# A change to a kernel

A Trainium2 kernel in Tile. Each change is traced through the code before it is run; then its result is given, and at the end why.

## The inputs

From the reference program:

~~~python
D_MODEL = 1024
BATCH = 1
SEQ = 256
DEPTH = 2
PLE_DIM = 256
MIX_WIDTH = 256
N_BRANCH = 4
S5_WIDTH = MIX_WIDTH
S5_GROUP = 16
S5_GROUPS = S5_WIDTH // S5_GROUP
S5_STATE = 64
MLA_HEADS = 4
MLA_NOPE = 64
MLA_ROPE = 32
MLA_V = 64
MLA_Q_LORA = 192
MLA_KV_LORA = 128
Q_BLOCK = 128
HG_HEADS = 4
HG_K = 64
HG_V = 64
HG_CHUNK = 16
RET_HEADS = 4
RET_K = 64
RET_V = 64
RET_CHUNK = 64
D_FF = 3584
N_EXPERTS = 8
TOP_K = 2
D_FF_EXPERT = 3584
MOE_BLOCK = 128
N_DENSE = (DEPTH + 1) // 2
N_MOE = DEPTH // 2
ROPE_BASE = 10000.0
EPS = 1e-5
NEG_INF = -1e30
ALPHA = (2 * DEPTH) ** 0.25
BETA = (8 * DEPTH) ** -0.25
IN_SPLITS = (S5_WIDTH, MLA_Q_LORA, MLA_KV_LORA, MLA_ROPE,
             HG_HEADS * HG_K, HG_HEADS * HG_K, HG_HEADS * HG_V, HG_HEADS * HG_V,
             RET_HEADS * RET_K, RET_HEADS * RET_K, RET_HEADS * RET_V, RET_HEADS * RET_V,
             N_BRANCH * D_MODEL)
D_IN = sum(IN_SPLITS)
kernel_name = 'hybrid_gated_s5_mla_hgrn2_retnet_deepnorm'
~~~

The reference program's inputs, by name, type and shape:

~~~text
x: float32 [1, 256, 1024]
p: float32 [2, 1, 256, 256]
positions: int32 [1, 256]
w_in: float32 [2, 1024, 6752]
s5_a_re: float32 [2, 16, 64]
s5_a_im: float32 [2, 16, 64]
s5_log_dt: float32 [2, 16]
s5_b_re: float32 [2, 16, 64, 16]
s5_b_im: float32 [2, 16, 64, 16]
s5_c_re: float32 [2, 16, 16, 64]
s5_c_im: float32 [2, 16, 16, 64]
s5_d: float32 [2, 256]
s5_w_glu: float32 [2, 256, 256]
mla_q_norm: float32 [2, 192]
mla_kv_norm: float32 [2, 128]
mla_w_uq: float32 [2, 192, 384]
mla_w_ukv: float32 [2, 128, 512]
hg_lb_raw: float32 [2, 256]
hg_norm: float32 [2, 256]
ret_gn_g: float32 [2, 256]
ret_gn_b: float32 [2, 256]
w_branch: float32 [2, 4, 256, 1024]
w_o: float32 [2, 1024, 1024]
ln1_g: float32 [2, 1024]
ln1_b: float32 [2, 1024]
ff_w_gate: float32 [1, 1024, 3584]
ff_w_up: float32 [1, 1024, 3584]
ff_w_down: float32 [1, 3584, 1024]
moe_router: float32 [1, 1024, 8]
moe_w_gate: float32 [1, 8, 1024, 3584]
moe_w_up: float32 [1, 8, 1024, 3584]
moe_w_down: float32 [1, 8, 3584, 1024]
ple_w_gate: float32 [2, 1024, 1024]
ple_w_proj: float32 [2, 256, 1024]
ln2_g: float32 [2, 1024]
ln2_b: float32 [2, 1024]
~~~

## The kernel

This version passes the check below. Parts that the changes do not touch are left out, as marked.

~~~python
import math
from contextlib import ExitStack
import numpy as np
import concourse.bass as bass
import concourse.tile as tile
from concourse import mybir
from concourse._compat import with_exitstack
F32 = mybir.dt.float32
F32R = mybir.dt.float32r
I32 = mybir.dt.int32
U8 = mybir.dt.uint8
AF = mybir.ActivationFunctionType
OP = mybir.AluOpType
PSUM = bass.MemoryType.PSUM
AX = mybir.AxisListType
P = 128
T = 256
NT = 2
D = 1024
KD = D // P
DEPTH = 2
DIN = 6752
FF = 3584
NE = 8
EPS = 1e-5
ALPHA = (2 * DEPTH) ** 0.25
MAGIC = 12582912.0
C_E = 0
C_L = C_E + 224
C_IOTA = C_L + 128
C_LOW = C_IOTA + 128
C_MIX = C_LOW + 64
C_FRQ = C_MIX
C_M64 = C_FRQ + 48
C_M16 = C_M64 + 2
C_ATT = C_M16 + 2
C_D = C_ATT + 256
C_DOFF = C_D + 512
C_N = C_DOFF + 512
# ... lines 40 to 66 left out
def split_const(x, bits, n):
    out = []
    for _ in range(n - 1):
        e = math.floor(math.log2(abs(x)))
        u = 2.0 ** (e - bits + 1)
        v = math.floor(x / u) * u
        out.append(v)
        x -= v
    return out + [float(np.float32(x))]
TWO_PI = split_const(2 * math.pi, 8, 4)
@with_exitstack
def tile_trunk(ctx, tc, x, p, positions, w_in, s5_a_re, s5_a_im, s5_log_dt, s5_b_re, s5_b_im, s5_c_re, s5_c_im,
# ... lines 79 to 83 left out
    V, G_, S, PE = nc.vector, nc.gpsimd, nc.scalar, nc.tensor
    def dr(t, off, ap):
        return bass.AP(tensor=t.tensor, offset=t.offset + off, ap=ap)
    const = ctx.enter_context(tc.tile_pool(name="const", bufs=1))
    wp = ctx.enter_context(tc.tile_pool(name="wp", bufs=1))
    act = ctx.enter_context(tc.tile_pool(name="act", bufs=1))
    sm = ctx.enter_context(tc.tile_pool(name="sm", bufs=4))
    drp = ctx.enter_context(tc.tile_pool(name="drp", bufs=1, space=bass.MemoryType.DRAM))
    ph = {}
    ps = ctx.enter_context(tc.tile_pool(name="ps", bufs=1, space=PSUM))
    def dump(name, ap):
        if dbg and name in dbg:
            nc.sync.dma_start(dbg[name], ap)
    def mm_bank(name):
        return ps.tile([P, 512], F32, tag="mm", bufs=4, name=name)
    def ax_bank(name):
        return ps.tile([P, 512], F32, tag="ax", bufs=4, name=name)
    def tmp(name, shape=None):
        return ph["tmp"].tile(shape or [P, 512], F32, tag="t2", bufs=ph["t2"], name=name)
    class Stream:
        def __init__(self):
            self.blocks, self.loaded, self.raws = [], 0, {}
            self.pieces, self.split, self.used, self.parts = [], 0, 0, {}
            self.free = [(wp, "raw", RAW_BUFS)] * RAW_BUFS
            self.pair = [(wp, None, HL_BUFS)] * HL_BUFS
            self.eng, self.on_pool = V, 0
        def add(self, key, src, cuts):
            b = len(self.blocks)
            self.blocks.append(src)
            for n, c in enumerate(cuts):
                self.pieces.append((key + (n,), b, c, n == len(cuts) - 1))
        def load(self, cuts=1):
            b = self.loaded
            if b < len(self.blocks):
                src = self.blocks[b]
                slot = self.free.pop(0)
                raw = slot[0].tile([P, src.shape[1], src.shape[2]], F32, tag=slot[1], bufs=slot[2], name="raw")
                n = src.shape[1] // cuts
                for c in range(cuts):
                    nc.sync.dma_start(raw[:, c * n:(c + 1) * n, :], src[:, c * n:(c + 1) * n, :])
                self.raws[b] = raw, slot
                self.loaded += 1
        def start(self, n=None, cuts=1):
            for _ in range(len(self.free) if n is None else n):
                self.load(cuts)
        def grow(self, slots):
            self.free += slots
            self.start()
        def widen(self, slots):
            self.pair = [q for q in self.pair if q[0] is wp] + slots
        def ahead(self, upto):
            while self.split < min(upto, len(self.pieces)):
# ... lines 136 to 140 left out
                if slot[1]:
                    both = slot[0].tile([P, 2] + shape[1:], F32R, tag=slot[1], bufs=slot[2], name="wparts")
                    hi, lo = both[:, 0], both[:, 1]
                else:
                    hi, lo = (wp.tile(shape, F32R, tag=t, bufs=HL_BUFS, name="w" + t) for t in ("hi", "lo"))
# ... lines 146 to 151 left out
                if last:
                    self.free.append(self.raws.pop(b)[1])
                    self.load()
        def take(self, *key, further=True):
            assert self.pieces[self.used][0][:-1] == key, (self.pieces[self.used], key)
            self.ahead(self.used + (len(self.pair) if further else 1))
            r = self.parts.pop(self.used)
            self.used += 1
            return r
        def next(self):
            self.ahead(self.used + len(self.pair))
    RAW_BUFS, HL_BUFS, MORE_BUFS = 3, 3, 11
    T2, Y_BUFS = 12, 2
    ws = Stream()
    ALL = slice(None)
    def halves(n, per):
        return [(slice(r, r + per), ALL) for r in range(0, n, per)]
    side = []
    def start_side(gen):
        side.append([gen, 0])
        return side[-1]
    def pump():
        for s_ in list(side):
            s_[1] -= 1
            if s_[1] <= 0:
                step_side(s_)
    def step_side(s_):
        try:
            s_[1] = next(s_[0]) or 1
        except StopIteration:
            side.remove(s_)
    def drain_side(s_, what=""):
        n = 0
        while s_ in side:
            step_side(s_)
            n += 1
        if n and dbg is not None:
            print("drained", what, n)
    def mm3(o, ah, al, bh, bl, start, stop):
        PE.matmul(o, ah, bh, start=start, stop=False)
        PE.matmul(o, ah, bl, start=False, stop=False)
        PE.matmul(o, al, bh, start=False, stop=stop)
    def rows(t, r0, k, c0, n, ld):
        return dr(t, r0 * ld + c0, [[ld, P], [ld * P, k], [1, n]])
    x_mid = drp.tile([T, D], F32, name="x_mid")
    def load_x(i):
        t = act.tile([P, NT, D], F32, tag="x", bufs=1, name="xt")
        for tt in range(NT):
            nc.sync.dma_start(t[:, tt, :], (x[0] if i == 0 else x_mid)[tt * P:(tt + 1) * P, :])
        return t
    mix_pool = tc.tile_pool(name="mixc", bufs=1, side="right")
    mixc = mix_pool.__enter__()
    def small(name, n=16, dtype=F32):
        return mixc.tile([P, n], dtype, name=name)
    cst = const.tile([P, C_MIX], F32, name="cst")
    cmix = mixc.tile([P, C_N - C_MIX], F32, name="cmix")
    msk = mixc.tile([P, 7, P], U8, name="msk")
# ... lines 209 to 212 left out
    mhalf = const.tile([P, 8], F32, name="mhalf")
    cols = mixc.tile([P, P], F32, name="cols")
# ... lines 215 to 218 left out
    rsin = mixc.tile([P, NT, 48], F32, name="rsin")
    rcos = mixc.tile([P, NT, 48], F32, name="rcos")
# ... lines 221 to 223 left out
    pwr = mixc.tile([P, 16, 8], F32, name="pwr")
    pwi = mixc.tile([P, 16, 8], F32, name="pwi")
    rtc = mixc.tile([P, 16, 64], F32, name="rtc")
    rts = mixc.tile([P, 16, 64], F32, name="rts")
    def reduce_angle(r, ang, k):
        V.tensor_scalar(k, ang, 1.0 / (2 * math.pi), MAGIC, op0=OP.mult, op1=OP.add)
        V.tensor_scalar(k, k, -MAGIC, None, op0=OP.add)
        V.scalar_tensor_tensor(r, k, -TWO_PI[0], ang, op0=OP.mult, op1=OP.add)
        for c in TWO_PI[1:]:
            V.scalar_tensor_tensor(r, k, -c, r, op0=OP.mult, op1=OP.add)
        V.tensor_scalar(r, r, -3.1415925, 3.1415925, op0=OP.max, op1=OP.min)
    def cmul(eng, o, a, b, u, v):
        eng.tensor_tensor(u, a[0], b[0], op=OP.mult)
        eng.tensor_tensor(v, a[1], b[1], op=OP.mult)
        eng.tensor_tensor(o[0], u, v, op=OP.subtract)
        eng.tensor_tensor(u, a[0], b[1], op=OP.mult)
        eng.tensor_tensor(v, a[1], b[0], op=OP.mult)
        eng.tensor_tensor(o[1], u, v, op=OP.add)
    stg = mixc.tile([P, P], F32, name="stg")
    sst = mixc.tile([P, 32], F32, name="sst")
    posi = mixc.tile([P, NT], I32, name="posi")
# ... lines 245 to 257 left out
    def setup(ready, pad):
# ... lines 259 to 275 left out
        ang, angk, angr = (mixc.tile([P, NT, 48], F32, name=n) for n in ("ang", "angk", "angr"))
        for tt in range(NT):
# ... lines 278 to 296 left out
        S.activation(rcos, angr, AF.Sin, scale=0.5)
        S.activation(stab, thr, AF.Sin)
        S.activation(hh, thr, AF.Sin, scale=0.5)
# ... lines 300 to 313 left out
        V.tensor_scalar(ctab, hh, 1.0, None, op0=OP.add)
# ... lines 315 to 325 left out
        V.tensor_tensor(near, zc, z, op=OP.is_equal)
# ... lines 327 to 329 left out
        V.tensor_scalar(mag, em, 1.0, None, op0=OP.add)
# ... lines 331 to 368 left out
        sq = [mixc.tile([P, 16, 1], F32, name=n) for n in ("sqc", "sqs")]
# ... lines 370 to 379 left out
    def s5_setup(i, s5, pad, bank, turn):
# ... lines 381 to 400 left out
        for n, src in enumerate((s5_c_re, s5_c_im)):
# ... lines 402 to 407 left out
        s5v = [ph["tmp"].tile([P, 8, 4, 32], F32, tag="t4", bufs=ph["t4"], name=n) for n in ("s5vr", "s5vi")]
        w = ph["tmp"].tile([P, 8, 4, 32], F32, tag="t4", bufs=ph["t4"], name="s5w")
# ... lines 410 to 420 left out
        dec = mixc.tile([P, 8, 64], F32, tag="dec", bufs=1, name="dec")
# ... lines 422 to 435 left out
        vt = [mixc.tile([P, 8, P], F32, tag=n, bufs=1, name=n) for n in ("s5tr", "s5ti")]
# ... lines 437 to 453 left out
        s5q = [mixc.tile([P, 8, 4, 32], F32, tag=n, bufs=1, name=n) for n in ("s5qr", "s5qi")]
# ... lines 455 to 464 left out
        toep = mixc.tile([P, 8, 4, 32], F32, tag="s5to", bufs=1, name="toep")
        yield from turn()
        for b2 in range(2):
            tb = bank("tb")
            for b in range(2):
                bb = 2 * b2 + b
                PE.matmul(tb[:, 256 * b:256 * b + 256], cst[:, C_E + 32 * (3 - bb):C_E + 32 * (3 - bb) + P], kr,
                          start=True, stop=True)
            S.copy(toep[:, :, 2 * b2:2 * b2 + 2, :], tb.rearrange("p (b g c) -> p g b c", b=2, g=8))
        s5.update(q=s5q, vt=vt, toep=toep, dec=dec, c=rtc[:, gs, :], s=rts[:, gs, :], d=d_col(i))
    def split_out(hi, lo, src, scale=None):
        if scale is None:
            S.activation(hi, src, AF.Copy)
            V.tensor_sub(lo, src, hi.bitcast(F32))
        else:
            S.activation(hi, src, AF.Copy, scale=scale)
            V.scalar_tensor_tensor(lo, src, scale, hi.bitcast(F32), op0=OP.mult, op1=OP.subtract)
    def new_parts():
        return [act.tile([P, KD, T], F32R, tag=t, bufs=1, name=t) for t in ("xh", "xl")]
    def channel_parts(src, tt, hi, lo):
        tsl = slice(tt * P, tt * P + P)
        for h in range(2):
            tp = ax_bank("xtp")
            for k in range(4):
                PE.transpose(tp[:, k * P:(k + 1) * P], src[:, tt, (4 * h + k) * P:(4 * h + k + 1) * P], ident)
            split_out(hi[:, 4 * h:4 * h + 4, tsl], lo[:, 4 * h:4 * h + 4, tsl], tp.rearrange("p (k t) -> p k t", k=4))
    def rsqrt_eps(ap, scale, n):
        G_.tensor_scalar(ap, ap, scale, EPS, op0=OP.mult, op1=OP.add)
        G_.tensor_tensor(ap, ap, mhalf[:, 0:n], op=OP.pow)
    def row_stats(src, tt):
        st = sm.tile([P, 2, 6], F32, tag="st", name="st")
        for h in range(2):
            V.bn_stats(st[:, h, :], src[:, tt, 512 * h:512 * h + 512])
        mv = sm.tile([P, 2], F32, tag="mv", name="mv")
        V.bn_aggr(mv, st)
        rsqrt_eps(mv[:, 1:2], 1.0, 1)
        return mv
    def normalize(src, tt, mv, gb):
        for h in range(2):
            hs = slice(512 * h, 512 * h + 512)
            V.scalar_tensor_tensor(src[:, tt, hs], src[:, tt, hs], mv[:, 0:1], gb[0][h], op0=OP.subtract, op1=OP.mult)
            V.scalar_tensor_tensor(src[:, tt, hs], src[:, tt, hs], mv[:, 1:2], gb[1][h], op0=OP.mult, op1=OP.add)
    def gain_rows(g_d, b_d, i, slot):
        if slot:
            t = slot[0].tile([P, 2, D], F32, tag=slot[1], bufs=slot[2], name="gb")
            gb = [[t[:, n, 512 * h:512 * h + 512] for h in range(2)] for n in range(2)]
        else:
            t = [ph["more"][0].tile([P, 2, 512], F32, tag="ye", bufs=2, name="gb") for _ in range(2)]
            gb = [[q[:, h, :] for h in range(2)] for q in t]
        for n, src in enumerate((g_d, b_d)):
            for h in range(2):
                nc.sync.dma_start(gb[n][h], dr(src, i * D + 512 * h, [[0, P], [1, 512]]))
        return gb
    def proj_tok(hi, lo, key, n, name, pieces=4, by_tile=False):
        banks = [mm_bank(name) for _ in range(NT)]
        def products(q, tt, w):
            tsl = slice(tt * P, tt * P + P)
            for r in range(2):
                kk = 2 * q + r
                mm3(banks[tt][:, :n], hi[:, kk, tsl], lo[:, kk, tsl], w[0][:, r, :], w[1][:, r, :], kk == 0, kk == KD - 1)
        q0 = 0
        if by_tile:
            q0 = 3
            w = [ws.take(*key, q // 2, further=q == 0) for q in range(q0)]
            for tt in range(NT):
                for q in range(q0):
                    products(q, tt, w[q])
                pump()
        for q in range(q0, pieces):
            w = ws.take(*key, q // 2)
            for tt in range(NT):
                products(q, tt, w)
# ... lines 537 to 554 left out
    def y_turn(n):
        ph["turns"] += 1
        while ORDER.index(n) >= ph["branches"] + ph["y"]:
            yield 1
    def waiting(name):
        return ph["pool"].tile([P, 512], F32, tag="yw", bufs=2, name=name)
    def y_parts(name):
        pool, tag, n = (ph["pool"], "y", ph["y"]) if ph["y"] else (ph["tmp"], "t2", ph["t2"])
        return [pool.tile([P, 2, T], F32R, tag=tag + (q if ph["y"] else ""), bufs=n, name=name + q) for q in "hl"]
# ... lines 564 to 581 left out
        G_.tensor_tensor(zc_, zc_, zd, op=OP.subtract)
        dec = s5["dec"].rearrange("p g a -> p (g a)")
        wr, wi = tmp("wr"), tmp("wi")
        V.tensor_tensor_scan(wr, dec, za, 0.0, op0=OP.mult, op1=OP.add)
        yield 1
        V.tensor_tensor_scan(wi, dec, zc_, 0.0, op0=OP.mult, op1=OP.add)
# ... lines 588 to 610 left out
        V.tensor_scalar(y2, y2, 0.044715, 1.0, op0=OP.mult, op1=OP.add)
        V.tensor_mul(y2, y2, ya)
        S.activation(y2, y2, AF.Tanh, scale=math.sqrt(2.0 / math.pi))
        yield 1
        V.scalar_tensor_tensor(ya, y2, 1.0, ya, op0=OP.add, op1=OP.mult)
# ... lines 616 to 633 left out
        S.activation(sg, zps, AF.Tanh, scale=0.5)
# ... lines 635 to 640 left out
    def s5_input(ups):
        up = tmp("up", [P, 8, 64])
        for b in range(4):
            for q in range(4):
                dst = up[32 * b:32 * b + 32, q::4, :]
                src = ups[32 * q:32 * q + 32, :].rearrange("p (j a b) -> p j a b", j=2, b=4)[:, :, :, b]
                if (b + q) % 2:
                    S.copy(dst, src)
                else:
                    V.tensor_copy(dst, src)
        return up
    def tok_to_y(src, name, scale=None):
        tp = ax_bank(name)
        for f in range(2):
            for tt in range(NT):
                PE.transpose(tp[:, f * T + tt * P:f * T + tt * P + P], src[:, tt, f * P:f * P + P], ident)
        hi, lo = y_parts(name)
        split_out(hi.rearrange("p f t -> p (f t)"), lo.rearrange("p f t -> p (f t)"), tp, scale)
        return hi, lo
    def row_bcast(src, i, name):
        t = ph["tmp"].tile([P, 256], F32, tag="rowb", bufs=3, name=name)
        nc.sync.dma_start(t, dr(src, i * 256, [[0, P], [1, 256]]))
        return t
    def silu2(ps_ap, name):
        t = ph["tmp"].tile([P, 256], F32, tag="silu", bufs=2, name=name)
        S.activation(t, ps_ap, AF.Tanh, scale=0.5)
        o = ph["tmp"].tile([P, 256], F32, tag="gate", bufs=4, name=name + "g")
        V.scalar_tensor_tensor(o, t, 1.0, ps_ap, op0=OP.add, op1=OP.mult)
        return o
    def hgrn_in(i, qps, fps):
        own = act.tile([P, 4, 512], F32, tag="pr", bufs=1, name="hg")
# ... lines 672 to 675 left out
        S.activation(th_, qps, AF.Tanh, scale=0.5)
        over = tmp("over")
        V.scalar_tensor_tensor(over, fps, -1.0, xm, op0=OP.mult, op1=OP.subtract)
        V.scalar_tensor_tensor(q, th_, 1.0, qps, op0=OP.add, op1=OP.mult)
        S.activation(e, xm, AF.Exp)
        l1, l2 = tmp("l1"), tmp("l2")
        S.activation(l1, e, AF.Ln, bias=1.0)
# ... lines 683 to 694 left out
    def heads_scores(lhs, rhs, lhs_sl, rhs_sl, name):
        banks = [ax_bank(name + "0"), ax_bank(name + "1")]
        n = len(lhs_sl)
        for L in range(2):
            for c in range(n):
                for h in range(2):
                    hs = slice(64 * h, 64 * h + 64)
                    o = banks[h][:, (L * n + c) * P:(L * n + c + 1) * P]
                    PE.matmul(o, lhs[hs, L, lhs_sl[c]], rhs[hs, L, rhs_sl[c]], start=True, stop=True)
        return banks
    T0, T1 = slice(0, P), slice(P, 2 * P)
    def hgrn_mixer(i, q, k, pm, sm_, late, res):
        G_.memset(sm_, 0.0)
        A = [tmp("hgA%d" % h, [P, 4, P]) for h in range(2)]
# ... lines 709 to 714 left out
        for j in range(8):
            m = 1 << j
            vw = lambda t: t.rearrange("p (n h m) -> p n h m", h=2, m=m)
            E, X = tmp("hgE"), tmp("hgX")
# ... lines 719 to 737 left out
            else:
                bk = heads_scores(f2(X), f2(X), (T0,), (T1,), "hgo")
                off = [ph["tmp"].tile([P, 2, P], F32, tag="O%d" % h, bufs=1, name="hgO%d" % h) for h in range(2)]
# ... lines 741 to 752 left out
        for tt in range(NT):
            G_.tensor_tensor(gates[tt], gates[tt], ng, op=OP.mult)
        yield 1
        ss = sm.tile([P, 8], F32, tag="ss", name="ss")
# ... lines 757 to 761 left out
        for tt in range(NT):
# ... lines 763 to 766 left out
    def heads_out(A, off, v, name):
        o = ax_bank(name)
        for h in range(4):
            L, r = h // 2, h % 2
            hs = slice(64 * h, 64 * h + 64)
            PE.matmul(o[:, 64 * h:64 * h + 64], A[r][:, 2 * L, :], v[:, 0, hs], start=True, stop=True)
            o1 = o[:, 256 + 64 * h:256 + 64 * h + 64]
            PE.matmul(o1, off[r][:, L, :], v[:, 0, hs], start=True, stop=False)
            PE.matmul(o1, A[r][:, 2 * L + 1, :], v[:, 1, hs], start=False, stop=True)
        return o
    def rope(dst, src, cos, sin, shape, half):
        n = shape[1] * shape[2] * shape[3]
        a, b = tmp("ropa"), tmp("ropb")
        vw = lambda t: t[:, 0:n].rearrange("p (h c d) -> p h c d", c=2, d=half)
        V.tensor_tensor(vw(a), src, cos, op=OP.mult)
        V.tensor_tensor(vw(b), src, sin, op=OP.mult)
        V.tensor_tensor(dst[:, :, 0, :], vw(a)[:, :, 0, :], vw(b)[:, :, 1, :], op=OP.subtract)
        V.tensor_tensor(dst[:, :, 1, :], vw(a)[:, :, 1, :], vw(b)[:, :, 0, :], op=OP.add)
    def ret_rope(qkps):
        rs = []
        for tt in range(NT):
            r = tmp("rrope")
            bc = lambda t: t[:, tt, None, None, :].to_broadcast([P, 8, 2, 32])
            rope(r.rearrange("p (h c d) -> p h c d", c=2, d=32), qkps[tt].rearrange("p (h c d) -> p h c d", c=2, d=32),
                 bc(cos_r), bc(sin_r), [P, 8, 2, 32], 32)
            rs.append(r)
        return rs
    def ret_mixer(i, rs, late, res):
        yield 2
        rT = ph["tmp"].tile([P, 4, T], F32, tag="t4", bufs=ph["t4"], name="rT")
        for tt in range(NT):
# ... lines 798 to 803 left out
        A = [tmp("rA%d" % h, [P, 4, P]) for h in range(2)]
        off = [ph["tmp"].tile([P, 2, P], F32, tag="O%d" % h, bufs=1, name="rO%d" % h) for h in range(2)]
# ... lines 806 to 814 left out
        gg, gb = row_bcast(ret_gn_g, i, "rgg"), row_bcast(ret_gn_b, i, "rgb")
# ... lines 816 to 821 left out
        mu = sm.tile([P, 8], F32, tag="ss", name="mu")
        V.tensor_reduce(mu, o8, axis=AX.X, op=OP.add)
# ... lines 824 to 828 left out
        gbs = [ph["tmp"].tile([P, 256], F32, tag="gateb", bufs=2, name="rgbt") for _ in range(NT)]
        for tt in range(NT):
# ... lines 831 to 833 left out
        ss = sm.tile([P, 8], F32, tag="ss", name="rss")
# ... lines 835 to 838 left out
        for tt in range(NT):
# ... lines 840 to 845 left out
    def mla_mixer(i, cn, res):
        t3 = lambda name, shape: ph["tmp"].tile(shape, F32, tag="t3", bufs=3, name=name)
# ... lines 848 to 852 left out
        ms = sm.tile([P, NT, 2], F32, tag="ms", name="ms")
        junk = tmp("junk")
        for tt in range(NT):
# ... lines 856 to 860 left out
        kpe = ph["tmp"].tile([P, NT, 32], F32, tag="kpe", bufs=1, name="kpe")
        for tt in range(NT):
# ... lines 863 to 866 left out
        for tt in range(NT):
# ... lines 868 to 871 left out
        for tt in range(NT):
# ... lines 873 to 882 left out
        for tt in range(NT):
# ... lines 884 to 894 left out
        for tt in range(NT):
# ... lines 896 to 902 left out
        qT = ph["tmp"].tile([P, 4, T], F32, tag="t4", bufs=ph["t4"], name="mqT")
        kT = ph["tmp"].tile([P, 4, T], F32, tag="t4", bufs=ph["t4"], name="mkT")
        for src, dst in ((qs, qT), (ks, kT)):
# ... lines 906 to 911 left out
        scale = 96.0 ** -0.5
        rs = sm.tile([P, NT, 4], F32, tag="mrs", bufs=1, name="mrs")
# ... lines 914 to 916 left out
        for tt, hs in units:
# ... lines 918 to 926 left out
            mx = sm.tile([P, 4], F32, tag="mmx", name="mmx")
# ... lines 928 to 932 left out
        for (tt, hs), sc in zip(units, scs):
# ... lines 934 to 953 left out
    ORDER = (2, 1, 3, 0)
    SEQ = [(q + " g10 g11 b0 g20 g21 b1 g30 g31 b2 b3").split() for q in (
        "ig g00 qf u c g01 qk vg", "ig qf g00 u c g01 qk vg")]
    def plan_ffn(add, units, wg, wu, wd, r_in, r_out):
        last = None
        for e in units:
            for j in range(7):
                for nm, w in (("fg", wg), ("fu", wu)):
                    for h in range(2):
                        add((nm, e, j, h), r_in(w, e, 4 * h, 4, 512 * j, 512), halves(4, 2))
                if last:
                    plan_down(add, wd, r_out, *last)
                last = e, j
        plan_down(add, wd, r_out, *last)
    def plan_down(add, wd, r_out, e, j):
        for c in range(2):
            add(("fd", e, j, c), r_out(wd, e, 4 * j + 2 * c, 2, 0, D), halves(2, 1))
    def plan(i):
        def win(key, c0, n, per):
            a = 4 if n > 256 else 8
            for b in range(KD // a):
                ws.add((key, i, b), rows(w_in, i * D + a * b * P, a, c0, n, DIN), halves(a, per))
        def gate(n, h):
            win(("g", n, h), 2656 + n * D + 512 * h, 512, 2)
        def branch(n):
            ws.add(("br", n, i), rows(w_branch, (i * 4 + n) * 256, 2, 0, D, D), [(ALL, slice(0, 512)), (ALL, slice(512, D))])
        def ple(c):
            ws.add(("pg", i, c), rows(ple_w_gate, i * D, 8, 256 * c, 256, D), halves(8, 4))
        cols_ = {"ig": (1120, 512, 2), "qf": (608, 512, 2), "u": (0, 256, 4), "c": (256, 352, 2), "qk": (1632, 512, 2),
                 "vg": (2144, 512, 2)}
        for q in SEQ[i]:
            if q in cols_:
                win(q, *cols_[q])
            elif q[0] == "g":
                gate(ORDER[int(q[1])], int(q[2]))
            else:
                branch(ORDER[int(q[1])])
        for c in range(4):
            ws.add(("wo", i, c), rows(w_o, i * D + 2 * c * P, 2, 0, D, D), halves(2, 1))
        ws.add(("pp", i), rows(ple_w_proj, i * 256, 2, 0, D, D), [(ALL, slice(0, 512)), (ALL, slice(512, D))])
        l = i // 2
        for c in range(4):
            ple(c)
        if i % 2 == 0:
            plan_ffn(ws.add, [0], ff_w_gate, ff_w_up, ff_w_down,
                     lambda w, e, r, k, c, n: rows(w, l * D + r * P, k, c, n, FF),
                     lambda w, e, r, k, c, n: rows(w, l * FF + r * P, k, c, n, D))
        else:
            plan_ffn(ws.add, range(NE), moe_w_gate, moe_w_up, moe_w_down,
                     lambda w, e, r, k, c, n: rows(w, (l * NE + e) * D + r * P, k, c, n, FF),
                     lambda w, e, r, k, c, n: rows(w, (l * NE + e) * FF + r * P, k, c, n, D))
    def mixers(i, xh, xl, s5, ready, end):
        res, hl, rl = {}, {}, {}
        def prepare_s5():
            pad = act.tile([P, 2048], F32, tag="x", bufs=1, name="pad")
            yield from setup(ready, pad)
            yield from s5_setup(0, s5, pad, ax_bank, lambda: ())
        def val_gate(key, late, by_tile=False):
            b = proj_tok(xh, xl, key, 512, "pvg", by_tile=by_tile)
            v = tmp("hv", [P, NT, 256])
            g = []
            for tt in range(NT):
                S.copy(v[:, tt, :], b[tt][:, 0:256])
                g.append(silu2(b[tt][:, 256:512], "sg%d" % tt))
            late.update(v=v, g=g)
            pump()
        first_ = start_side(prepare_s5()) if i == 0 else None
        gens = {}
        def sec_ig():
            val_gate(("ig", i), hl, True)
        def sec_qf():
            qf = proj_feat(xh, xl, ("qf", i), 4, "pqf")
            while "lb" not in ready:
                step_side(first_)
            gens[2] = start_side(hgrn_mixer(i, *hgrn_in(i, qf[0], qf[1]), hl, res))
            pump()
        def sec_u():
            u = proj_feat(xh, xl, ("u", i), 2, "pu")
            gens[0] = start_side(s5_mixer(i, s5_input(u[0]), s5, res))
            pump()
        def sec_c():
            c = proj_tok(xh, xl, ("c", i), 352, "pc")
            cs = ph["tmp"].tile([P, NT, 352], F32, tag="cs", bufs=1, name="cs")
            for tt in range(NT):
                S.copy(cs[:, tt, :], c[tt][:, 0:352])
            gens[1] = start_side(mla_mixer(i, cs, res))
            pump()
        def sec_qk():
            qk = proj_tok(xh, xl, ("qk", i), 512, "pqk")
            gens[3] = start_side(ret_mixer(i, ret_rope(qk), rl, res))
            pump()
        def sec_vg():
            val_gate(("vg", i), rl)
        flat = lambda t, b: t[:, 2 * b:2 * b + 2, :].rearrange("p f t -> p (f t)")
        thg = {}
        def gates(n, h):
            pool, tag = ((ph["pool"], "thg"), (act, "pr"), (act, "x"), (act, "pr"))[ORDER.index(n)]
            if h == 0:
                thg[n] = pool.tile([P, KD, T], F32, tag=tag, bufs=1, name="thg")
            if tag == "x" and first_:
                drain_side(first_, "S5 matrices")
            g = proj_feat(xh, xl, (("g", n, h), i), 4, "pgt")
            for b in range(2):
                S.activation(flat(thg[n], 2 * h + b), g[b], AF.Tanh, scale=0.5)
            pump()
            finished()
        parts = []
        def finished():
            if ph["turns"] == 4:
                end()
        def branch(n, first=False, last=False):
            drain_side(gens[n], "mixer %d of layer %d" % (n, i))
            y = res[n]
# ... lines 1067 to 1097 left out
        xt = load_x(i)
        branch(ORDER[3], last=True)
        return parts, xt
    def last_products(todo, banks, finish):
        for tt in range(NT):
            tsl = slice(tt * P, tt * P + P)
            for (lh, ll), (wh, wl), a, z in todo:
                for h in range(2):
                    hs = slice(512 * h, 512 * h + 512)
                    mm3(banks[tt][h], lh[:, tsl], ll[:, tsl], wh[:, 0, hs], wl[:, 0, hs], a, z)
            finish(tt)
    def ln_parts(src, add, gb, todo, banks, fill):
        parts = new_parts()
        st = [sm.tile([P, 2, 6], F32, tag="st", name="st") for _ in range(NT)]
        mv = [sm.tile([P, 2], F32, tag="mv", name="mv") for _ in range(NT)]
        def stats(tt, h):
            add(tt, h, banks[tt][h])
            V.bn_stats(st[tt][:, h, :], src[:, tt, 512 * h:512 * h + 512])
        def spread(tt):
            V.bn_aggr(mv[tt], st[tt])
            rsqrt_eps(mv[tt][:, 1:2], 1.0, 1)
        base = ws.used
        def split(eng, n):
            ws.eng = eng
            ws.ahead(base + n)
# ... lines 1123 to 1142 left out
        ws.eng = V
        return parts
    def out_proj(i, mh, ml, xt, pj):
        gb = ph["gb1"] if i % 2 else gain_rows(ln1_g, ln1_b, i, (ph["pool"], "gain1", 1))
# ... lines 1147 to 1164 left out
        def add(tt, h, b):
            hs = slice(512 * h, 512 * h + 512)
            V.scalar_tensor_tensor(xt[:, tt, hs], xt[:, tt, hs], ALPHA, b, op0=OP.mult, op1=OP.add)
        def embed(h):
            wh, wl = ws.take("pp", i, further=False)
            hs = slice(512 * h, 512 * h + 512)
            for tt in range(NT):
                tsl = slice(tt * P, tt * P + P)
                b = ax_bank("ppp")
                for kk in range(2):
                    mm3(b, ptp[0][:, kk, tsl], ptp[1][:, kk, tsl], wh[:, kk, :], wl[:, kk, :], kk == 0, kk == 1)
                for c in range(2):
                    S.activation(pj[2 * h + c][:, tt, :], b[:, 256 * c:256 * c + 256], AF.Copy, scale=0.5)
        xh, xl = ln_parts(xt, add, gb, todo, banks, [lambda: embed(0), lambda: embed(1)])
        pr = act.tile([P, NT, D], F32, tag="pr", bufs=1, name="pr")
        S.mul(pr, xt, ALPHA)
        return xt, xh, xl, pr
    def ple_quarter(i, c, xh, xl, pj, pr):
        b = mm_bank("ppg")
        w = [ws.take("pg", i, c, further=q == 0) for q in range(2)]
        for tt in range(NT):
            tsl = slice(tt * P, tt * P + P)
            for kk in range(KD):
                wh, wl = w[kk // 4]
                mm3(b[:, tt * T:tt * T + T], xh[:, kk, tsl], xl[:, kk, tsl], wh[:, kk % 4, :], wl[:, kk % 4, :],
                    kk == 0 and tt == 0, kk == KD - 1 and tt == 1)
            pump()
        t = tmp("plt", [P, NT, 256])
        cs = slice(256 * c, 256 * c + 256)
        S.activation(t, b.rearrange("p (a n) -> p a n", a=2), AF.Tanh, scale=0.5)
        V.scalar_tensor_tensor(t, t, 1.0, pj[c], op0=OP.add, op1=OP.mult)
        G_.tensor_tensor(pr[:, :, cs], pr[:, :, cs], t, op=OP.add)
    def ffn(units, nt, before, down_end):
        def up_feat(u, j):
# ... lines 1199 to 1212 left out
            for b in range(2):
                g = tmp("ffg")
                S.activation(g, bk["fg"][b], AF.Silu)
                V.tensor_mul(g, g, bk["fu"][b])
                split_out(*(t[:, 2 * b:2 * b + 2, :].rearrange("p f t -> p (f t)") for t in h2), g)
            return h2, None
        def hidden():
            return [ph["pool"].tile([P, 4, nt * P], F32R, tag="ht" + t, bufs=2, name="ht" + t) for t in "hl"]
        def up_tok(u, j):
            bk = {}
            hi, lo = u["x"]
            for w in ("fg", "fu"):
                bk[w] = mm_bank("pff")
                for q in range(4):
                    wh, wl = u["take"](w, j, q // 2)
                    for r in range(2):
                        kk = 2 * q + r
                        mm3(bk[w], hi[:, kk, :], lo[:, kk, :], wh[:, r, :], wl[:, r, :], kk == 0, kk == KD - 1)
                    pump()
            g = tmp("ffg")
            S.activation(g, bk["fg"], AF.Silu)
            V.tensor_mul(g, g, bk["fu"])
            h2 = hidden()
            def turn():
                yield 1
                tp = mm_bank("ftp")
                for c in range(4):
                    PE.transpose(tp[:, c * P:(c + 1) * P], g[:, c * P:(c + 1) * P], ident)
                split_out(*h2, tp.rearrange("p (c t) -> p c t", c=4))
            return h2, start_side(turn())
        def down(u, j, h2, side_, last):
            if side_:
                drain_side(side_, "turn")
            if j == 0:
                u["acc"] = [[ax_bank("pdn") for _ in range(2)] for _ in range(nt)]
            todo, late = [], 4 if last and nt > 1 else 0
            for c in range(4):
                kk = 4 * j + c
                w = u["take"]("fd", j, c // 2, further=c <= 4 - late)
                if late and c == 0:
                    ws.widen([])
                lh, ll = (t[:, c, :] for t in h2)
                if c >= 4 - late:
                    todo.append(((lh, ll), w, kk == 0, kk == 27))
                    continue
                for tt in range(nt):
                    tsl = slice(tt * P, tt * P + P)
                    for h in range(2):
                        hs = slice(512 * h, 512 * h + 512)
                        mm3(u["acc"][tt][h], lh[:, tsl], ll[:, tsl], w[0][:, 0, hs], w[1][:, 0, hs], kk == 0, kk == 27)
                pump()
            if j == 6:
                down_end(u, todo)
        pending = None
        for n, u in enumerate(units):
            for j in range(7):
                before(n, j)
                now = (u, j) + ((up_feat if nt > 1 else up_tok)(u, j))
                if pending:
                    down(*pending, False)
                pending = now
        down(*pending, True)
    def dense(i, xh, xl, pj, pr, gb, s5):
        for c in range(4):
            ple_quarter(i, c, xh, xl, pj, pr)
        res = []
        def add(tt, h, b):
            hs = slice(512 * h, 512 * h + 512)
            V.tensor_add(pr[:, tt, hs], pr[:, tt, hs], b)
        def end(u, todo):
            res.extend(ln_parts(pr, add, gb, todo, u["acc"], [fill0, lambda: drain_side(s5_)]))
        def turn():
            while not ph["spare"]:
                yield 1
        pad = ph["pool"].tile([P, 2, D], F32, tag="gain1", bufs=1, name="pad").rearrange("p a d -> p (a d)")
        s5_ = start_side(s5_setup(i + 1, s5, pad, mm_bank, turn))
        def fill0():
            ph["spare"] = True
            for _ in range(4):
                step_side(s5_)
        ffn([dict(x=(xh, xl), take=lambda w, *k, **kw: ws.take(w, 0, *k, **kw))], NT, lambda n, j: None, end)
        return res
    def router(i):
        l = i // 2
        wr = tmp("wr", [P, KD, NE])
        wrh, wrl = (ph["pool"].tile([P, KD, NE], F32R, tag="wr" + n, bufs=1, name="wr" + n) for n in "hl")
        nc.sync.dma_start(wr, dr(moe_router, l * D * NE, [[NE, P], [NE * P, KD], [1, NE]]))
        split_out(wrh, wrl, wr)
        return wrh, wrl
    def moe(i, xt, xh, xl, pj, pr, wr, more):
        l = i // 2
        iota = cst[:, C_IOTA:C_IOTA + P]
        pos, sel, gw = (sm.tile([P, NT, NE], F32, tag=t, bufs=1, name=t) for t in ("pos", "sel", "gw"))
        cnt = sm.tile([P, 1], I32, tag="cnt", bufs=1, name="cnt")
        def route():
            lg = sm.tile([P, NT, NE], F32, tag="lg", bufs=1, name="lg")
            mx = sm.tile([P, NT], F32, tag="rmx", bufs=1, name="rmx")
            low = cst[:, C_LOW:C_LOW + 64].rearrange("p (e j) -> p e j", e=8)
            lp, lq = ax_bank("lp"), ax_bank("lq")
            for kk in range(KD):
                mm3(lp[0:8, 0:T], wr[0][:, kk, :], wr[1][:, kk, :], xh[:, kk, :], xl[:, kk, :], kk == 0, kk == KD - 1)
            lgt = tmp("lgt")
            S.copy(lgt[0:8, 0:T], lp[0:8, 0:T])
# ... lines 1316 to 1320 left out
            ones = tmp("ones")
            G_.memset(ones[:, 0:P], 1.0)
            c1 = tmp("c1", [P, NT, 8, 8])
            c2 = tmp("c2", [P, NT, 8, 8])
            V.tensor_reduce(mx, lg, axis=AX.X, op=OP.max, negate=True)
            for tt in range(NT):
                S.activation(gw[:, tt, :], lg[:, tt, :], AF.Exp, bias=mx[:, tt:tt + 1])
            V.tensor_tensor(c2, lj, le, op=OP.is_equal)
            V.tensor_tensor(c1, lj, le, op=OP.is_gt)
# ... lines 1330 to 1344 left out
            all_ = sm.tile([P, NE], F32, tag="all", bufs=1, name="all")
            V.tensor_copy(all_, pp[:, 16:24])
            V.tensor_add(all_, all_, pp[:, 24:32])
            cmx = sm.tile([P, 1], F32, tag="cmx", bufs=1, name="cmx")
            V.tensor_reduce(cmx, all_, axis=AX.X, op=OP.max)
            V.tensor_copy(cnt, cmx)
        def prepare(pcol, scol, wcol, e):
            oh = ph["pool"].tile([P, NT, P], F32, tag="oh", bufs=1, name="oh")
            e["ohT"] = ohT = ph["pool"].tile([P, T], F32R, tag="ohT", bufs=2, name="ohT")
            for tt in range(NT):
                V.tensor_scalar(oh[:, tt, :], iota, pcol(tt), scol(tt), op0=OP.is_equal, op1=OP.mult)
            yield 1
            if e.get("first"):
                gh, gl = (ph["more"][0].tile([P, KD, P], F32R, tag="ye", bufs=2, name="g" + t) for t in "hl")
            else:
                both = act.tile([P, 2, KD, P], F32R, tag="xl" if e.get("odd") else "xh", bufs=1, name="ghl")
                gh, gl = both[:, 0], both[:, 1]
            e["x"] = gh, gl
            for k4 in range(2):
                b = ax_bank("gat")
                for k in range(4):
                    ks = slice((4 * k4 + k) * P, (4 * k4 + k + 1) * P)
                    for tt in range(NT):
                        PE.matmul(b[:, k * P:(k + 1) * P], xt[:, tt, ks], oh[:, tt, :], start=tt == 0, stop=tt == 1)
                split_out(*(t[:, 4 * k4:4 * k4 + 4, :].rearrange("p k t -> p (k t)") for t in (gh, gl)), b)
                yield 1
            tp = ax_bank("ohp")
            for tt in range(NT):
                PE.transpose(tp[:, tt * P:tt * P + P], oh[:, tt, :], ident)
            for tt in range(NT):
                PE.matmul(tp[:, 256:257], oh[:, tt, :], wcol(tt), start=tt == 0, stop=tt == 1)
            e["ws"] = sm.tile([P, 1], F32, tag="ws", bufs=2, name="ws")
            S.copy(ohT, tp[:, 0:256])
            S.copy(e["ws"], tp[:, 256:257])
        def combine(e, parts):
            yield 1
            for tt in range(NT):
                for h, (yh, yl) in enumerate(parts):
                    cb = ax_bank("cmb")
                    PE.matmul(cb, e["ohT"][:, tt * P:tt * P + P], yh, start=True, stop=False)
                    PE.matmul(cb, e["ohT"][:, tt * P:tt * P + P], yl, start=False, stop=True)
                    hs = slice(512 * h, 512 * h + 512)
                    V.tensor_add(pr[:, tt, hs], pr[:, tt, hs], cb)
                    yield 1
        def down_end(e, todo):
            parts = []
            for h in range(2):
                both = ph["more"][0].tile([P, 2, 512], F32R, tag="ye", bufs=2, name="ye")
                yh, yl = both[:, 0], both[:, 1]
                split_out(yh, yl, e["acc"][0][h], e["ws"])
                parts.append((yh, yl))
            ws.on_pool = 2
            e["side"] = start_side(combine(e, parts))
        r_ = start_side(route())
        step_side(r_)
        ple_quarter(i, 0, xh, xl, pj, pr)
        ple_quarter(i, 1, xh, xl, pj, pr)
        drain_side(r_, "route")
        es = [dict(first=e == 0, odd=e % 2, take=lambda w, *k, e=e, **kw: ws.take(w, e, *k, **kw)) for e in range(NE)]
        def prep(e):
            return start_side(prepare(lambda tt: pos[:, tt, e:e + 1], lambda tt: sel[:, tt, e:e + 1],
                                      lambda tt: gw[:, tt, e:e + 1], es[e]))
        ws.widen([])
        ws.grow([more] * 2)
        state = {"p": prep(0)}
        step_side(state["p"])
        ple_quarter(i, 2, xh, xl, pj, pr)
        ple_quarter(i, 3, xh, xl, pj, pr)
        def before(e, j):
            if j == 0:
                drain_side(state["p"], "preparation of %d" % e)
            if j == 3 and e + 1 < NE:
                state["p"] = prep(e + 1)
        ffn(es, 1, before, down_end)
        drain_side(es[-1]["side"], "last")
        many = nc.values_load(cnt[0:1, 0:1], min_val=0, max_val=T)
        with tc.If(many > P):
            rest = sm.tile([P, 3, NT, NE], F32, tag="rest", bufs=1, name="rest")
            V.tensor_scalar(rest[:, 0], pos, -float(P), None, op0=OP.add)
            V.tensor_copy(rest[:, 1], sel)
            V.tensor_copy(rest[:, 2], gw)
            with tc.For_i(0, NE, 1) as ei:
                now = sm.tile([P, 3, NT], F32, tag="now", bufs=1, name="now")
                V.tensor_copy(now, rest[:, :, :, 0])
                nxt = sm.tile([P, 3, NT, NE - 1], F32, tag="nxt", bufs=1, name="nxt")
                V.tensor_copy(nxt, rest[:, :, :, 1:NE])
                V.tensor_copy(rest[:, :, :, 0:NE - 1], nxt)
                more = Stream()
                def blk(w, e, r0, k, c0, n):
                    v = w[l, bass.ds(ei, 1)].rearrange("o (a p) n -> p (o a) n", p=P)
                    return v[:, r0:r0 + k, c0:c0 + n]
                plan_ffn(more.add, [0], moe_w_gate, moe_w_up, moe_w_down, blk, blk)
                more.start()
                e_ = dict(take=lambda w, *k, **kw: more.take(w, 0, *k, **kw))
                drain_side(start_side(prepare(lambda tt: now[:, 0, tt:tt + 1], lambda tt: now[:, 1, tt:tt + 1],
                                              lambda tt: now[:, 2, tt:tt + 1], e_)))
                ffn([e_], 1, lambda n, j: None, down_end)
                drain_side(e_["side"])
    for i in range(DEPTH):
        plan(i)
    nc.sync.dma_start(cst[:, 0:C_L], cst_d[:, 0:C_L])
    x0 = load_x(0)
    ws.start(1, 2)
    ws.start(1)
    small_loads(nc.sync)
    ws.start()
    ready, s5 = set(), {}
    xh, xl = new_parts()
    for tt in range(NT):
        channel_parts(x0, tt, xh, xl)
    for i in range(DEPTH):
        last = i == DEPTH - 1
        pool = tc.tile_pool(name="mix%d" % i, bufs=1, reuse_waits="tile")
        tpool = tc.tile_pool(name="tmp%d" % i, bufs=1, reuse_waits="tile", side="right")
        ph.update(pool=pool.__enter__(), tmp=tpool.__enter__(), t2=T2, t4=3, y=Y_BUFS, branches=0, turns=0)
        ph.pop("left", None)
        order = tc.manual_schedule(engines={mybir.EngineType.SP})
        def end():
            if "left" not in ph:
# ... lines 1464 to 1466 left out
                if last:
                    mix_pool.__exit__(None, None, None)
                    more_pool = ctx.enter_context(tc.tile_pool(name="more", bufs=1, reuse_waits="tile", side="right"))
                    ph["more"] = more_pool, "more", MORE_BUFS
                    ph["left"] = MORE_BUFS - 2
                    ph["gb1"] = gain_rows(ln1_g, ln1_b, i, None)
            n = min(ph["left"], 2)
            ws.grow([ph["more"]] * n if n else [])
            ph["left"] -= n
        (mh, ml), xt = mixers(i, xh, xl, s5, ready, end)
        assert not side
        order.__exit__(None, None, None)
        if ph["left"]:
            ws.grow([ph["more"]] * ph["left"])
        pool.__exit__(None, None, None)
        pool = tc.tile_pool(name="ffn%d" % i, bufs=1, reuse_waits="tile")
        ph.update(pool=pool.__enter__(), t2=4, t4=3, y=0, spare=False)
        ph["tmp"] = ph["pool"]
        more = ph["more"] if last else (ph["pool"], "more", 2)
        ws.widen([more] * 2)
        pj = [ph["pool"].tile([P, NT, 256], F32, tag="ht" + "hl"[c % 2], bufs=2, name="pj") for c in range(4)]
        wr = router(i) if i % 2 else None
        xt, xh, xl, pr = out_proj(i, mh, ml, xt, pj)
        dump("x1_%d" % i, xt)
        if i % 2 == 0:
            gb = gain_rows(ln2_g, ln2_b, i, (ph["pool"], "gain2", 1))
            xh, xl = dense(i, xh, xl, pj, pr, gb, s5)
            for tt in range(NT):
                nc.sync.dma_start(x_mid[tt * P:(tt + 1) * P, :], pr[:, tt, :])
        else:
            moe(i, xt, xh, xl, pj, pr, wr, more)
            gb = gain_rows(ln2_g, ln2_b, i, ws.free.pop(0))
            for tt in range(NT):
                normalize(pr, tt, row_stats(pr, tt), gb)
                nc.sync.dma_start(out[0, tt * P:(tt + 1) * P, :], pr[:, tt, :])
        dump("x2_%d" % i, pr)
        pool.__exit__(None, None, None)
_INS = ['x', 'p', 'positions', 'w_in', 's5_a_re', 's5_a_im', 's5_log_dt', 's5_b_re', 's5_b_im', 's5_c_re', 's5_c_im',
        's5_d', 's5_w_glu', 'mla_q_norm', 'mla_kv_norm', 'mla_w_uq', 'mla_w_ukv', 'hg_lb_raw', 'hg_norm',
        'ret_gn_g', 'ret_gn_b', 'w_branch', 'w_o', 'ln1_g', 'ln1_b', 'ff_w_gate', 'ff_w_up', 'ff_w_down',
        'moe_router', 'moe_w_gate', 'moe_w_up', 'moe_w_down', 'ple_w_gate', 'ple_w_proj', 'ln2_g', 'ln2_b']
_OUTS = [((1, 256, 1024), 'float32')]
def kernel(**inputs):
# ... lines 1510 to 1513 left out
    from concourse.bass_utils import run_bass_kernel_spmd as _run
    nc = _bacc.Bacc("TRN2", target_bir_lowering=False, num_devices=1)
    arrays, args = {}, []
    consts = dict(zip(("cst", "msk"), const_blocks()))
    for name in _INS + ["cst", "msk"]:
        a = _np.ascontiguousarray(inputs[name] if name in inputs else consts[name])
        arrays[f"in_{name}_dram"] = a
        args.append(nc.dram_tensor(f"in_{name}_dram", a.shape, _mybir.dt.from_np(a.dtype), kind="ExternalInput").ap())
    for i, (shape, dtype) in enumerate(_OUTS):
        dt = _mybir.dt.from_np(_np.dtype(dtype))
        args.append(nc.dram_tensor(f"out_{i}_dram", shape, dt, kind="ExternalOutput").ap())
    with _tile.TileContext(nc, schedule_with_timeline_sim=True) as tc:
        tile_trunk(tc, *args)
    r = _run(nc, [arrays], core_ids=[0])
# ... lines 1528 to 1530 left out
~~~

## The check

Each version is built for the chip and then run in the instruction-level simulator with its race detector on. The run must end, and the outputs must be finite and agree with the reference within bounds. A version can fail by a data race, a semaphore race, a deadlock, NaN or inf, wrong values, a read of memory that it has not written, or a refusal by the build. The simulator fills memory that was never written with NaN and refuses most reads of bytes that still belong to an earlier tile. Tile gives a tile its slot at its first write; tiles of one tag take their slots in the order in which the code first writes them, while other ready work may be reordered; a deadlock over slots is found when the kernel is built. The race detector takes semaphore waits and drains, with what follows from them, as order. Queue order serves between TensorE's matmuls and transposes, except in the row-tile case below; on another engine it does not order a compute instruction's write after an earlier compute instruction's read, whatever the distance. It also counts as data races, when nothing orders them, two engines on one PSUM bank and 32-partition quadrant, reads included; two matmuls from different row tiles of one tiling mode into one bank and quadrant; and two Pool instructions in which different Q7 cores both read or both write the same 16 partitions, the cores being counted from each operand's start partition. A wait on an engine's compute instruction covers its earlier compute instructions. Most reads of SBUF or PSUM bytes last written under another tensor's name are refused, padding included.

## Change 1, to the kernel above

~~~diff
--- before.py
+++ after.py
@@ -499,11 +499,12 @@
         V.bn_aggr(mv, st)
         rsqrt_eps(mv[:, 1:2], 1.0, 1)
         return mv
-    def normalize(src, tt, mv, gb):
-        for h in range(2):
+    def normalize(src, tt, mv, gb, dst=None, halves=(0, 1)):
+        dst = dst or src
+        for h in halves:
             hs = slice(512 * h, 512 * h + 512)
-            V.scalar_tensor_tensor(src[:, tt, hs], src[:, tt, hs], mv[:, 0:1], gb[0][h], op0=OP.subtract, op1=OP.mult)
-            V.scalar_tensor_tensor(src[:, tt, hs], src[:, tt, hs], mv[:, 1:2], gb[1][h], op0=OP.mult, op1=OP.add)
+            V.scalar_tensor_tensor(dst[:, tt, hs], src[:, tt, hs], mv[:, 0:1], gb[0][h], op0=OP.subtract, op1=OP.mult)
+            V.scalar_tensor_tensor(dst[:, tt, hs], dst[:, tt, hs], mv[:, 1:2], gb[1][h], op0=OP.mult, op1=OP.add)
     def gain_rows(g_d, b_d, i, slot):
         if slot:
             t = slot[0].tile([P, 2, D], F32, tag=slot[1], bufs=slot[2], name="gb")
@@ -1246,6 +1247,17 @@
             if j == 0:
                 u["acc"] = [[ax_bank("pdn") for _ in range(2)] for _ in range(nt)]
             todo, late = [], 4 if last and nt > 1 else 0
+            if j == 6 and u.get("final"):
+                ws_ = [u["take"]("fd", j, c // 2) for c in range(4)]
+                for cs in ((0, 1), (2, 3)):
+                    for h in range(2):
+                        hs = slice(512 * h, 512 * h + 512)
+                        for c in cs:
+                            mm3(u["acc"][0][h], h2[0][:, c, :], h2[1][:, c, :], ws_[c][0][:, 0, hs], ws_[c][1][:, 0, hs],
+                                False, c == 3)
+                        if cs[0]:
+                            u["final"](h)
+                return
             for c in range(4):
                 kk = 4 * j + c
                 w = u["take"]("fd", j, c // 2, further=c <= 4 - late)
@@ -1261,7 +1273,7 @@
                         hs = slice(512 * h, 512 * h + 512)
                         mm3(u["acc"][tt][h], lh[:, tsl], ll[:, tsl], w[0][:, 0, hs], w[1][:, 0, hs], kk == 0, kk == 27)
                 pump()
-            if j == 6:
+            if j == 6 and not u.get("final"):
                 down_end(u, todo)
         pending = None
         for n, u in enumerate(units):
@@ -1299,7 +1311,7 @@
         nc.sync.dma_start(wr, dr(moe_router, l * D * NE, [[NE, P], [NE * P, KD], [1, NE]]))
         split_out(wrh, wrl, wr)
         return wrh, wrl
-    def moe(i, xt, xh, xl, pj, pr, wr, more):
+    def moe(i, xt, xh, xl, pj, pr, wr, more, gains, write):
         l = i // 2
         iota = cst[:, C_IOTA:C_IOTA + P]
         pos, sel, gw = (sm.tile([P, NT, NE], F32, tag=t, bufs=1, name=t) for t in ("pos", "sel", "gw"))
@@ -1400,6 +1412,16 @@
         ple_quarter(i, 0, xh, xl, pj, pr)
         ple_quarter(i, 1, xh, xl, pj, pr)
         drain_side(r_, "route")
+        st = [sm.tile([P, 2, 6], F32, tag="st", name="st") for _ in range(NT)]
+        def final(h):
+            e, hs = es[-1], slice(512 * h, 512 * h + 512)
+            y = tmp("yef")
+            S.activation(y, e["acc"][0][h], AF.Copy, scale=e["ws"])
+            for tt in range(NT):
+                cb = ax_bank("cmb")
+                PE.matmul(cb, e["ohT"][:, tt * P:tt * P + P].bitcast(F32), y, start=True, stop=True)
+                V.tensor_add(pr[:, tt, hs], pr[:, tt, hs], cb)
+                V.bn_stats(st[tt][:, h, :], pr[:, tt, hs])
         es = [dict(first=e == 0, odd=e % 2, take=lambda w, *k, e=e, **kw: ws.take(w, e, *k, **kw)) for e in range(NE)]
         def prep(e):
             return start_side(prepare(lambda tt: pos[:, tt, e:e + 1], lambda tt: sel[:, tt, e:e + 1],
@@ -1415,8 +1437,10 @@
                 drain_side(state["p"], "preparation of %d" % e)
             if j == 3 and e + 1 < NE:
                 state["p"] = prep(e + 1)
+        es[-1]["final"] = final
         ffn(es, 1, before, down_end)
-        drain_side(es[-1]["side"], "last")
+        gb = gains()
+        write(pr, st, gb)
         many = nc.values_load(cnt[0:1, 0:1], min_val=0, max_val=T)
         with tc.If(many > P):
             rest = sm.tile([P, 3, NT, NE], F32, tag="rest", bufs=1, name="rest")
@@ -1440,6 +1464,26 @@
                                               lambda tt: now[:, 2, tt:tt + 1], e_)))
                 ffn([e_], 1, lambda n, j: None, down_end)
                 drain_side(e_["side"])
+            for tt in range(NT):
+                for h in range(2):
+                    V.bn_stats(st[tt][:, h, :], pr[:, tt, 512 * h:512 * h + 512])
+            write(pr, st, gb)
+    def write(src, st, gb):
+        o = act.tile([P, NT, D], F32, tag="x", bufs=1, name="o")
+        mv = [sm.tile([P, 3], F32, tag="mv", name="mv") for _ in range(NT)]
+        for tt in range(NT):
+            V.bn_aggr(mv[tt][:, 0:2], st[tt])
+            rsqrt_eps(mv[tt][:, 1:2], 1.0, 1)
+        G_.tensor_scalar(mv[1][:, 2:3], mv[1][:, 0:1], mv[1][:, 1:2], -1.0, op0=OP.mult, op1=OP.mult)
+        hs = slice(512, 1024)
+        S.activation(o[:, 1, hs], src[:, 1, hs], AF.Identity, scale=mv[1][:, 1:2], bias=mv[1][:, 2:3])
+        G_.tensor_tensor(o[:, 1, hs], o[:, 1, hs], gb[0][1], op=OP.mult)
+        G_.tensor_tensor(o[:, 1, hs], o[:, 1, hs], gb[1][1], op=OP.add)
+        for tt, h in ((0, 0), (0, 1), (1, 0), (1, 1)):
+            if (tt, h) != (1, 1):
+                normalize(src, tt, mv[tt], gb, o, (h,))
+            hs = slice(512 * h, 512 * h + 512)
+            nc.sync.dma_start(out[0, tt * P:(tt + 1) * P, hs], o[:, tt, hs])
     for i in range(DEPTH):
         plan(i)
     nc.sync.dma_start(cst[:, 0:C_L], cst_d[:, 0:C_L])
@@ -1494,11 +1538,7 @@
             for tt in range(NT):
                 nc.sync.dma_start(x_mid[tt * P:(tt + 1) * P, :], pr[:, tt, :])
         else:
-            moe(i, xt, xh, xl, pj, pr, wr, more)
-            gb = gain_rows(ln2_g, ln2_b, i, ws.free.pop(0))
-            for tt in range(NT):
-                normalize(pr, tt, row_stats(pr, tt), gb)
-                nc.sync.dma_start(out[0, tt * P:(tt + 1) * P, :], pr[:, tt, :])
+            moe(i, xt, xh, xl, pj, pr, wr, more, lambda: gain_rows(ln2_g, ln2_b, i, ws.free.pop(0)), write)
         dump("x2_%d" % i, pr)
         pool.__exit__(None, None, None)
 _INS = ['x', 'p', 'positions', 'w_in', 's5_a_re', 's5_a_im', 's5_log_dt', 's5_b_re', 's5_b_im', 's5_c_re', 's5_c_im',
~~~

### Trace

1. Hunks in order.
 - `normalize`: gains `dst` and `halves`; the first op writes `dst` from `src`, the second works in place on `dst`.
 - `down`: a branch for `j == 6 and u.get("final")`; takes four "fd" pieces, multiplies into `u["acc"][0][0..1]` ("ax" banks), calls `final(h)`, returns. `down_end` is skipped for that unit.
 - `moe` signature: adds `gains`, `write`.
 - `st` and `final(h)`: two `sm` tiles of tag "st"; `y` in tag "t2"; `cb` in "ax"; updates `pr`, runs `bn_stats`.
 - After `ffn(es, ...)`: the drain of the last side goes; `gb = gains()` and `write(pr, st, gb)` now stand before `values_load` and `tc.If`.
 - End of the If body: fresh `bn_stats`, a second `write(pr, st, gb)`.
 - `write`: new tile `o` in `act`, tag "x", bufs=1; `mv` is [P, 3], tag "mv"; ScalarE, Pool and VectorE normalize into `o`; four DMAs to `out`.
 - Layer loop: the old tail is removed, and `gain_rows` on `ws.free.pop(0)` is passed as a lambda.

2. `normalize`: layer calls without `dst` keep `dst = src`, both halves, the same two ops. With `dst=o`, the first op reads `src` and writes `o`; the second reads and writes `o`. The values match the old form. Closed.

3. The four takes. After `ws.widen([])` the pair list holds the three `wp` entries. Let N be the number of pieces. Taking N-4 runs `ahead` up to N-1, so N-4, N-3, N-2 are split. Taking N-3 splits N-1, which needs the slot of N-4, whose matmuls are traced later. Is that a cycle? The loop `for cs in ((0, 1), (2, 3))` runs c=0 and c=1 for both halves first; these need only N-4 and N-3, both already split. They free the slot of N-4, then N-1 is split, then c=2 and c=3 run. No edge leads back. The middle lines of `ahead` are left out, but the count of three comes from `HL_BUFS`. Closed.

4. Accumulation for expert 7. j=0, c=0 opened each bank with start (`kk == 0`). In the new branch start is False throughout, and stop is set at c=3. `final(0)` reads bank h=0 after its c=3 product; bank h=1 still receives c=2 and c=3, in another bank. K is 128, M is 128, N is 512, as in the old loop. Closed.

5. `final`. `S.activation(y, acc, AF.Copy, scale=e["ws"])` uses the same operand form as `split_out`. The matmul takes `ohT` bitcast to F32 and F32 `y`, so both operands are fp32. Its "ax" demand: two `acc` banks plus two `cb` make four, equal to bufs=4. Could expert 6's `combine` still hold banks? It is started at `down_end` of expert 6 and steps five times under the pumps of expert 7, eight per `up_tok`, so it ends well before j=6. `pr` receives its adds on VectorE before `bn_stats` reads it. Closed.

6. Does skipping `down_end` leave a missing key? `es[-1]["side"]` is no longer read. In the If, `e_` has no "final", so `down_end` runs and sets `e_["side"]`. Closed.

7. `st` and `mv`. The `sm` pool has bufs=4; `st` holds two tiles live to the end of the If, first written in `final`, both halves written before `bn_aggr`. `mv` takes two in each `write`, and column 2 is needed only for `mv[1]`, written by Pool before the ScalarE op reads it. Pool reads SBUF only. Closed.

8. `gb` slot. `ws.free.pop(0)` now runs before the If and `gb` lives through the second `write`. If that slot is a `wp` "raw" one, the inner Stream has only the other two; each raw is released after its splits. Whether it is "raw" or "more" depends on the order of frees. No cycle is shown here.

9. `o` in tag "x". `load_x` allocates `act.tile([P, NT, D], F32, tag="x", bufs=1, name="xt")`. In layer 1, `mixers` ends with `xt = load_x(i)` and returns it; `out_proj` updates it in place and returns `xt`; `moe` receives it. Some lines of `out_proj` are left out, but `add` and the final `return xt` work on that name. So the single "x" slot holds `xt` throughout `moe`. When is it last read?

10. `prepare` has `PE.matmul(b[:, k * P:(k + 1) * P], xt[:, tt, ks], oh[:, tt, :], ...)`. It runs for experts 0 to 7, and again inside `with tc.If(many > P)`, in the `For_i` body, through `prepare(..., e_)`. That body is emitted whatever the runtime count is. The release of `xt` depends on all its accessors, hence also on these matmuls in the If.

11. In the earlier version nothing took tag "x" again after `xt`; normalization was in place on `pr`. Now the first `write` stands before the If, and its first write to `o` is `S.activation(o[:, 1, hs], src[:, 1, hs], ...)`, with `src` being `pr`. That write needs the "x" slot, so it needs the release of `xt`, so it must follow the If.

12. Could the first `write` simply be moved behind the If? The same activation reads `pr`. In the If, `combine` does `V.tensor_add(pr[:, tt, hs], pr[:, tt, hs], cb)`, a write after that read, so the If must follow the activation. An If block is one unit for the scheduler, so its matmuls cannot be pulled out ahead. The cycle is closed: activation to slot of `xt`, to the If's matmuls, to the If's adds to `pr`, back to the activation. It rests on no timing and on no runtime value.

13. The remaining place: the second `write` in the If again takes tag "x" for a new `o`, after the first `o`; its stores overwrite `out`. This lies behind the cycle in step 12 and adds no earlier failure.

14. Weighing: steps 2 to 7 close; step 8 shows no cycle. Steps 9 to 12 give a slot deadlock certain on every schedule, met while the kernel is scheduled, before any simulation. The forecast is a deadlock over the single "x" slot, found by the build.

Verdict before the run: it deadlocks (chance of passing: 4 in 100).

### Result

The version deadlocked.

~~~text
DeadlockException: Deadlock detected!
Tile o_17360 (needed by I-17373, InstTensorScalarPtr from kernel.py::506) is waiting for a slot of tag 'x' of pool 'act' (bufs=1); all of that tag's slots are held by xt_8073.
If the tiles on a line above must be live at the same time, raise bufs= for their tag or give some of them another tag.
  line 1565, in kernel: with _tile.TileContext(nc, schedule_with_timeline_sim=True) as tc:
~~~

## Trying a fix

Steps 9 to 12 found it: `o_17360` waits for the single "x" slot held by `xt_8073`. I-17373 is the first op of `normalize`, line 506, not the activation named there. `o` needs a slot whose earlier tenants die before the If: "xl" qualifies; "xh" serves `prepare` there.

~~~diff
--- before.py
+++ after.py
@@ -1470,5 +1470,5 @@
             write(pr, st, gb)
     def write(src, st, gb):
-        o = act.tile([P, NT, D], F32, tag="x", bufs=1, name="o")
+        o = act.tile([P, NT, D], F32, tag="xl", bufs=1, name="o")
         mv = [sm.tile([P, 3], F32, tag="mv", name="mv") for _ in range(NT)]
         for tt in range(NT):
~~~

Expert 7 is the last "xl" tenant, read only by its own up products; `e_` has no "odd" and takes "xh". The second `o` waits only for the first one's stores. All tenants are 8 KiB per partition, so space is unchanged. The main risk is `gb` living through the If, perhaps in a "raw" slot. Hidden value or race faults weigh less, so passing is likely. Chance of passing: 85 in 100.

The patched version passed the check.

The run confirms that no wait for a tile's slot is left that can never end; the patched version was not run on a chip. The patch cures the fault and gives up no part of the change. `prepare` in the If takes "xh" only after `o`, so that use does not rule "xh" out. Expert 7's "xl" pair is read not "only by its own up products": `V.tensor_sub(lo, src, hi.bitcast(F32))` reads it earlier. No hunk was tested alone.

## Why change 1 failed

The rule, from the code and the message: a `bufs=1` tag gives its slot to a later tile only after the earlier tile's last access. Before the change, normalization ran in place on `pr` behind the If, so no printed line asked for tag "x" again while `xt` still had readers there.

On a chip. The build stops while the instructions are being ordered, so no program exists and nothing reaches a chip.

The trace in hindsight. The forecast was right, and steps 9 to 12 decided it. Step 11 expected `S.activation` on `o` to be the waiting write; the message names another write of `o`, the first op of `normalize`, which waits on the same slot. Step 3 rested on left-out lines of `ahead`, and step 9 on some of `out_proj`; the message settles step 9. The doubt that step 8 left open on the gain slot is settled for the check by the patched version, which passed with those lines unchanged.

To carry over. When a change gives a new tile a single-buffer tag and moves its first write ahead of a conditional block, list every later access to the tile that already holds that tag, including those inside the block, and check that none of them must itself come after an instruction that uses the new tile.
